# A change to a kernel

A Trainium2 kernel in Tile. Each change is traced through the code before it is run; then its result is given, and at the end why.

## The inputs

From the reference program:

~~~python
D_MODEL = 1024
BATCH = 1
SEQ = 1024
DEPTH = 1
CHUNK = 64
A_HEADS = 8
A_DK = 128
A_DV = 128
A_CONV = 4
A_W = A_HEADS * A_DV
B_HEADS = 16
B_DH = 64
B_W = B_HEADS * B_DH
B_PREV_CHUNKS = 8
B_MAX_REL = 256
B_REL_SIZE = CHUNK - 1 + B_MAX_REL + 1
D_FF = 2816
FFN_CONV = 3
N_BRANCHES = 2
IN_SPLITS = (3 * A_W, 4 * A_W, 4 * A_W + A_HEADS, 4 * A_W + 2 * A_HEADS,
             4 * A_W + 2 * A_HEADS + B_W, 4 * A_W + 2 * A_HEADS + 2 * B_W,
             4 * A_W + 2 * A_HEADS + 3 * B_W)
IN_COLS = 4 * A_W + 2 * A_HEADS + 3 * B_W + N_BRANCHES * D_MODEL
DEEPNORM_ALPHA = (2.0 * DEPTH) ** 0.25
DEEPNORM_BETA = (8.0 * DEPTH) ** -0.25
LN_EPS = 1e-5
RMS_EPS = 1e-6
L2_EPS = 1e-6
NEG_INF = -1e30
kernel_name = "hybrid_deltanet_bandattn_convffn_deepnorm_adaln"
_drawn_inputs = setup_inputs
def setup_inputs(seed: int = 0) -> dict:
    key = jax.random.key(seed)
    ks = jax.random.split(key, 24)
    def nrm(k, shape, scale):
        return jax.random.normal(k, shape, jnp.float32) * scale
    L = DEPTH
    x = nrm(ks[0], (BATCH, SEQ, D_MODEL), 1.0)
    c = nrm(ks[1], (BATCH, D_MODEL), 1.0)
    w_ada = nrm(ks[2], (L, D_MODEL, 6 * D_MODEL), D_MODEL ** -0.5)
    b_ada = nrm(ks[3], (L, 6 * D_MODEL), 0.02)
    w_in = nrm(ks[4], (L, D_MODEL, IN_COLS), D_MODEL ** -0.5)
    b_gate = nrm(ks[5], (L, N_BRANCHES * D_MODEL), 0.1)
    conv_a = nrm(ks[6], (L, A_CONV, 3 * A_W), A_CONV ** -0.5)
    a_log = jnp.log(jax.random.uniform(ks[7], (L, A_HEADS), jnp.float32, minval=1.0, maxval=16.0))
    dt = jnp.exp(jax.random.uniform(ks[8], (L, A_HEADS), jnp.float32,
                                    minval=math.log(1e-3), maxval=math.log(1e-1)))
    dt_bias = dt + jnp.log(-jnp.expm1(-dt))
    norm_a = 1.0 + nrm(ks[9], (L, A_DV), 0.05)
    rel_bias = nrm(ks[10], (L, B_HEADS, B_REL_SIZE), 0.2)
    w_branch_a = nrm(ks[11], (L, A_W, D_MODEL), A_W ** -0.5)
    w_branch_b = nrm(ks[12], (L, B_W, D_MODEL), B_W ** -0.5)
    w_o = nrm(ks[13], (L, D_MODEL, D_MODEL), DEEPNORM_BETA * D_MODEL ** -0.5)
    ln1_g = 1.0 + nrm(ks[14], (L, D_MODEL), 0.05)
    ln1_b = nrm(ks[15], (L, D_MODEL), 0.02)
    w_up = nrm(ks[16], (L, D_MODEL, 2 * D_FF), D_MODEL ** -0.5)
    conv_ffn = nrm(ks[17], (L, FFN_CONV, 2 * D_FF), FFN_CONV ** -0.5)
    b_conv_ffn = nrm(ks[18], (L, 2 * D_FF), 0.02)
    w_down = nrm(ks[19], (L, D_FF, D_MODEL), DEEPNORM_BETA * D_FF ** -0.5)
    ln2_g = 1.0 + nrm(ks[20], (L, D_MODEL), 0.05)
    ln2_b = nrm(ks[21], (L, D_MODEL), 0.02)
    return {"x": x, "c": c, "w_ada": w_ada, "b_ada": b_ada, "w_in": w_in, "b_gate": b_gate,
            "conv_a": conv_a, "a_log": a_log, "dt_bias": dt_bias, "norm_a": norm_a,
            "rel_bias": rel_bias, "w_branch_a": w_branch_a, "w_branch_b": w_branch_b, "w_o": w_o,
            "ln1_g": ln1_g, "ln1_b": ln1_b, "w_up": w_up, "conv_ffn": conv_ffn,
            "b_conv_ffn": b_conv_ffn, "w_down": w_down, "ln2_g": ln2_g, "ln2_b": ln2_b}
def setup_inputs(seed=0):
    import zlib
    import numpy as np
    out = dict(_drawn_inputs(seed))
    spreads = {}
    factors = {'b_ada': 3.365,
     'b_gate': 8.0,
     'norm_a': 6.548,
     'rel_bias': 8.0,
     'ln1_b': 2.762,
     'b_conv_ffn': 8.0,
     'ln2_b': 2.756}
    for name, (base, spread) in spreads.items():
        noise = np.random.default_rng([zlib.crc32(name.encode()), seed]).standard_normal(out[name].shape)
        drawn = base * np.exp(spread * noise) if base else spread * noise
        out[name] = __import__('jax').numpy.asarray(drawn.astype(out[name].dtype))
    for name, factor in factors.items():
        out[name] = (out[name] * factor).astype(out[name].dtype)
    return out
~~~

## The kernel

This version passes the check below. Parts that the changes do not touch are left out, as marked.

~~~python
import math
from contextlib import ExitStack, contextmanager, nullcontext
import concourse.bass as bass
import concourse.tile as tile
from concourse import mybir
from concourse.masks import make_identity
from concourse._compat import with_exitstack
F32 = mybir.dt.float32
F32R = mybir.dt.float32r
AF = mybir.ActivationFunctionType
ALU = mybir.AluOpType
AX = mybir.AxisListType
PSUM = bass.MemoryType.PSUM
DRAM = bass.MemoryType.DRAM
P = 128
S = 1024
D = 1024
NK = 8
NT = 8
HA = 8
HB = 16
ALPHA = 2.0 ** 0.25
LN_EPS = 1e-5
RMS_EPS = 1e-6
L2_EPS = 1e-6
NEG = -1e30
PF = 0
PI = 2000
PT = 2000
PC = 2000
NB = {}
X1D = (5,)
TB = 0
X1L = 6
RB = 3
WB = 3
VJ = 5
GE = ()
H0 = 1
LAG0 = 2
PACC = 1
PTR = 0
G0 = 1
GA = (3, 2, 2, 2, 3, 2, 2, 99)
EP = (4,12)
OL = (1,3,5)
EPP = 1
POM = 1
PO = ((1, 5, 2, 3, 7, 6, 4), (1, 5, 2, 3, 7, 6, 4))
ED = ((4,0),(5,0),(5,1),(6,0))
TO = 1
TP = ()
M7 = (7, 6, 4)
T4P = ()
MS = 6
PWM = ()
PWL = 0
LP = (2,14)
TS = (0,1,2)
PL = (0,1,2,3)
XM = (0,2,4,6,7)
XP = (0,2)
GB = (0, 0, 0, 0, 0, 0, 0, 9)
_T, _E0, _E1 = ([f"{n}{i}" for i in range(m)] for n, m in (("T", 4), ("A", 7), ("B", 7)))
def _at(group, step_, n, first=0):
    return tuple((group, first + step_ * i) for i in range(n))
OB = (*_T, *_E0[0::2], *_E1[0:4], *_at("GO", 1024, 4))
MA = (_E1[5], _E1[6], _E0[1], _E0[3], _E0[5], "GT", "SA", "SB")
AT = {
    "wa": (*_E1[0:6], _T[2], _T[3]), "xj": tuple(_E0[2:7]), "h32": (_E1[6], "SA"), "wab": (_E0[0],),
    "acc0": _at("G", 256, 3, 2048), "v0": _at("G", 128, 4, 2816), "rab": _at("G", 0, 1, 3328), "abt": _at("G", 0, 1, 1024),
    "bb": _at("G", 0, 1, 3456), "mc": _at("G", 2, 4, 3472), "work": ("FT",),
    "tri": _at("C", 0, 1), "tt0": _at("C", 0, 1, 256),
    "hbg": _at("C", 0, 1, 512), "beta": _at("C", 0, 1, 528), "gc": _at("C", 0, 1, 592),
    "eg": _at("C", 0, 1, 656), "al": _at("C", 0, 1, 720), "dtb": _at("C", 0, 1, 728),
    "one": _at("C", 0, 1, 736),
    "tmp": tuple(_T), "dT": _at("G", 0, 1), "fa": _at("G", 0, 1, 1024), "dd": _at("G", 512, 2, 2048),
    "xt": _at("G", 256, 2, 3072), "zd": _at("G", 256, 2, 3584),
    "ft": _at("F", 256, 2), "pr": _at("F", 256, 2, 512), "gt": _at("GG", 512, 2),
    "vn": _at("V", 128, 3), "sn": _at("V", 128, 3, 384), "jk": _at("V", 0, 1, 768),
    **{n: (_E0[i], _E1[i]) for i, n in enumerate(("y0", "y1", "am", "at", "kd", "vs", "sz"))},
    "smss": _at("SM", 16, 2), "smtail": _at("SM", 4, 2, 32),
    **{"sm" + n: _at("SM", 8, 2, 40 + 16 * i)
       for i, n in enumerate(("egl", "kss", "rk", "bk", "bkk", "nbe", "eq", "so", "ro"))},
    "v": (*_T, _E1[5], _E1[6]), "qs": (_E0[0], _E0[1], "GT"), "kh": (_E0[2], _E0[3], "SA"),
    "kl": (_E0[4], _E0[5], "SB"), "ob": (_E0[6],), "ph": (_E1[0], _E1[2]), "pl": (_E1[1], _E1[3]), "ph0": ("GT",), "pl0": ("SB",),
    "phx": _at("X", 512, 2), "plx": _at("X", 512, 2, 256),
    "bt": _at("GA", 640, 2), "sb": (*_at("GA", 640, 4, 1280), ("FA", 384)),
    "ot": (("GA", 3840), ("FA", 0)), "mx": _at("FA", 4, 8, 256),
    "gb": _at("GB", 512, 2), "macc": _at("M", 0, 1),
    "st": _at("ST", 12, 2), "mv": _at("ST", 4, 4, 36), "gtb": (_E1[0],), "g1b": (_E1[1],),
    "b1b": (_E1[2],), "r": (_E1[3], ("GL", 0)), "x1": _at("GL", 1024, 2, 1024),
    "h2": _at("GL", 0, 1, 3072),
    "t2": ("T0", "T1", "T2", "T3"), "t3": ("A0", "A2", "A4", "A6"), "t4": ("B5", "B6", "A1", "A3"),
    "tf": _at("TF", 512, 2), "t2f": (*_at("TE", 512, 2), *_at("TO", 512, 2)),
    "wop": ("W3", "W4", "W5", "W6", "W7", "W8", "FT", "B4", "SA"), "wr": ("W0", "W1", "W2", "GT"),
    "ws": _at("S", 512, 2), "u": _at("U", 512, 2), "cc": ("B0", "B1", "B2"),
    "yy": ("B3", ("GF", 0), ("GF", 1024)), "c5": _at("GF", 512, 2, 2048), "u2": _at("GF", 512, 2, 3072),
    "dr": ("W0", "W1", "W2", "GT", "A0", "A2", "A4", "A6", "T0", "T1", "T2", "T3", "B5", "B6", "A1", "A3",
           "FT", "B4", "SA", "W3"),
    "dop": ("W4", "W5", "W6", "W7", "W8", *_at("L", 1024, 6)),
    "ds": (*_at("S", 512, 2), *_at("TA", 512, 2), *_at("GD", 512, 8)),
    "uu": (*_at("UA", 512, 2), *_at("UB", 512, 2)), "gfb": ("B2",),
    "lr": ("FT", "B4", "SA", "W3"),
    "lop": (*_at("L", 1024, 2, 6144), "B3", "W0", "W1", "W2", "GT", "A0", "A2", "A4", "A6", "T0", "T1", "T2", "T3",
            "B5"),
    "gb2": ("W4", "W5"), "sq": ("W6", "W7"), "acc": _at("ACC", 1024, 8), "xr": _at("GD", 1024, 4),
}
RINGS = {"d": (0, 1, 2), "c": (3, 4), "m": (5, 6), "i": (7,), "px": (3,), "pm": (4,),
         "qkv": (0, 1), "s": (5, 6, 2), "s0": (2, 5), "pt0": (6,), "pt": (3, 4), "po": (7,),
         "a": (0, 1), "b": (5, 6, 2), "mod": (7,),
         "wo": (0, 1, 3, 4), "t": (5, 6), "X": (2, 7), "Z": (0, 3), "Y": (1, 4), "V": (5, 6),
         "d0": (0, 1, 2, 3), "d1": (4, 5, 6, 7), "dn": (4, 5, 6, 7, 0, 1, 2, 3)}
class Pool:
    def __init__(self, pool, bufs):
        self.pool, self.bufs, self.count = pool, bufs, {}
    def tile(self, shape, dtype, *, tag, name, bufs=None):
        n = bufs or self.bufs
        i = self.count.get(tag, 0)
        self.count[tag] = i + 1
        return self.pool.tile(shape, dtype, tag=f"{tag}_{i % n}", name=name, bufs=1)
@contextmanager
def open_pool(tc, name, bufs=1, **kw):
    with tc.tile_pool(name=name, bufs=1, reuse_waits="tile", **kw) as p:
        yield Pool(p, bufs)
@with_exitstack
def hybrid_layer(
# ... lines 128 to 132 left out
):
    nc = tc.nc
    PE, DVE, ACT, POOL, SP = nc.tensor, nc.vector, nc.scalar, nc.gpsimd, nc.sync
    dbg = dbg or {}
    def pool(name, **kw):
        return open_pool(tc, name, **kw)
    def dump(key, src):
        if key in dbg:
            SP.dma_start(dbg[key], src)
    def f(ap):
        return ap.bitcast(F32)
    def split(h, l, src, he, le):
        if he is ACT:
            ACT.copy(h, src)
        else:
            he.tensor_copy(h, src)
        return le.tensor_tensor(l, src, f(h), ALU.subtract).ins
    def load_split(h, l, src, he, le, a=1):
        raw = W.tile([P, 1024], F32, tag="raw", bufs=RB, name=nm("raw"))
        SP.dma_start(raw.rearrange("p (a b) -> p a b", a=a) if a > 1 else raw, src)
        split(h, l, raw, he, le)
    def kview(w, c0, n):
        return w[:, c0:c0 + n].rearrange("(k p) n -> p k n", p=P)
    x2, out2 = x[0], out[0]
    w_ada2, w_in2 = w_ada[0], w_in[0]
    w_up2, w_down2, w_o2 = w_up[0], w_down[0], w_o[0]
    wbr = (w_branch_a[0], w_branch_b[0])
    cst = ctx.enter_context(pool("cst"))
    scr = ctx.enter_context(pool("scr", space=DRAM))
    oa_d = scr.tile([NK, P, S], F32, tag="oa_d", name="oa_d")
    ob_d = scr.tile([NK, P, S], F32, tag="ob_d", name="ob_d")
    x1_d = scr.tile([NT, P, D], F32, tag="x1_d", name="x1_d")
    rel_d = scr.tile([HB, P, 768], F32, tag="rel_d", name="rel_d")
    mod_d = scr.tile([1, 4 * D], F32, tag="mod_d", name="mod_d")
    gcum_d = scr.tile([HA, S], F32, tag="gcum_d", name="gcum_d")
    qk_d = scr.tile([2 * NK, P, S], F32, tag="qk_d", name="qk_d")
    gates_d = scr.tile([2 * NK, P, S], F32, tag="gates_d", name="gates_d")
    ident = cst.tile([P, P], F32, tag="ident", name="ident")
    make_identity(nc, ident)
    mhalf = cst.tile([P, 2 * NT], F32, tag="mhalf", name="mhalf")
    POOL.memset(mhalf, -0.5)
    ones = cst.tile([P, P], F32, tag="ones", name="ones")
    DVE.memset(ones, 1.0)
    VO = {"c": 0, "b_ada": 8, "b_gate": 56, "b_ffn": 72, "conv_a": 116, "norm": 212,
          "ln1g": 213, "ln1b": 221, "conv_f": 229}
    vt = cst.tile([P, 361], F32, tag="vt", name="vt")
    def col(key, i):
        return vt[:, VO[key] + i:VO[key] + i + 1]
    uid = [0]
    def nm(s):
        uid[0] += 1
        return f"{s}_{uid[0]}"
    W = ctx.enter_context(pool("W"))
    hpool = ctx.enter_context(pool("hT"))
    hh = hpool.tile([P, NK, S], F32R, tag="hh", name="hh")
    hl = hpool.tile([P, NK, S], F32R, tag="hl", name="hl")
    slots = ctx.enter_context(pool("slots"))
    banks = ctx.enter_context(tc.tile_pool(name="ps", bufs=1, reuse_waits="tile", space=PSUM))
    turn, groups = {}, {}
    def group(key, slot, n, dtype=F32):
        if slot in ("hh", "hl"):
            groups[key] = hpool.tile([P, n], dtype, tag=slot, name=nm(slot))
        else:
            groups[key] = place(slot, [P, n], dtype, slot)
    def place(at, shape, dtype, name):
        if isinstance(at, str):
            if at[0] == "W":
                i = int(at[1:])
                return W.pool.tile(shape, dtype, tag=f"{('raw', 'wh', 'wl')[i // 3]}_{i % 3}", name=nm(name), bufs=1)
            return slots.tile(shape, dtype, tag=at, name=nm(name))
        v = groups[at[0]][:, at[1]:at[1] + math.prod(shape[1:])]
        if len(shape) == 3:
            v = v.rearrange("p (a b) -> p a b", a=shape[1])
        elif len(shape) == 4:
            v = v.rearrange("p (a b c) -> p a b c", a=shape[1], b=shape[2])
        return v
    def step(ring, seq):
        i = turn.get(ring, 0)
        turn[ring] = i + 1
        return seq[i % len(seq)]
    def ring(key, shape, dtype=F32):
        return place(step(key, AT[key]), shape, dtype, key)
    def pbank(name, ring_):
        b = step("ps_" + ring_, RINGS[ring_])
        return banks.tile([P, 512], F32, tag=f"b{b}", name=name, bufs=1)
    def mtile(name, tag="m"):
        return pbank(name, tag)
    def dhalf(name):
        return pbank(name, "d")
    def wblock(src, a, he=ACT, le=POOL):
        wh = W.tile([P, 1024], F32R, tag="wh", bufs=WB, name=nm("wh"))
        wl = W.tile([P, 1024], F32R, tag="wl", bufs=WB, name=nm("wl"))
        load_split(wh, wl, src, he, le, a)
        return (wh.rearrange("p (a b) -> p a b", a=a), wl.rearrange("p (a b) -> p a b", a=a))
    def mm_fm(ps, w, rh, rl, n, ks=range(NK)):
        wh, wl = w
        for k in ks:
            for a, r in ((wh, rh), (wh, rl), (wl, rh)):
                PE.matmul(ps, a[:, k, :], r[k][:, 512 * n:512 * n + 512],
                          start=(k == 0 and a is wh and r is rh),
                          stop=(k == NK - 1 and a is wl))
# ... lines 234 to 239 left out
    POOL.affine_select(out=tri, in_=tri, pattern=[[1, P]], compare_op=ALU.is_ge,
                       fill=0.0, base=0, channel_multiplier=-1)
# ... lines 242 to 245 left out
        POOL.affine_select(out=sl, in_=sl, pattern=[[-1, 8], [1, 32]],
                           compare_op=ALU.not_equal, fill=1.0, base=-8 * q,
                           channel_multiplier=0)
    csil = cst.tile([P, NK], F32, tag="csil", name="csil")
    hbg = ring("hbg", [P, 2 * NK])
    def vectors(o, group, eng=SP):
        v = ring("v0", [P, P])
        r = 0
        for s_ in group:
            n = s_.shape[0]
            eng.dma_start(v[r:r + n, :], s_)
            r += n
        pv = pbank(nm("pv"), "px")
        PE.transpose(pv[:, :r], v[:r, :], ident[:r, :r])
        ACT.copy(vt[:, o:o + r], pv[:, :r])
    def rows(v):
        return v.rearrange("(r p) -> r p", p=P)
# ... lines 263 to 265 left out
    GC = 7 * D + 2 * HA
# ... lines 267 to 279 left out
    def ab_weights():
        raw = ring("rab", [P, NK, 16])
        SP.dma_start(raw, kview(w_in2, 4 * D, 16))
        wab = ring("wab", [P, NK, 32], F32R)
        split(wab[:, :, 0:16], wab[:, :, 16:32], raw, DVE, POOL)
        al = ring("al", [P, HA])
        dtb = ring("dtb", [P, HA])
        SP.dma_start(al, a_log.partition_broadcast(P).rearrange("p o h -> p (o h)"))
        SP.dma_start(dtb, dt_bias.partition_broadcast(P).rearrange("p o h -> p (o h)"))
        ACT.activation(al, al, AF.Exp)
        return wab, al, dtb
# ... lines 291 to 305 left out
    def load_x(j):
        xj = ring("xj", [P, NT, P])
        SP.dma_start(xj, x2[:, j * P:j * P + P].rearrange("(t p) n -> p t n", p=P))
        return xj
    LEAD, LAG = 2, LAG0
    first = {"k": (D, "d", "d"), "g": (GC, "m", "m"), "q": (0, "d", "i")}
    wfirst, pend = {}, {}
    def first_weights(m):
        wfirst[m] = wblock(kview(w_in2, first[m][0], P), NK)
    def dense_chunk(k):
        for m in first:
            if m not in pend:
                pend[m] = [pbank(nm("pfirst"), r) for r in first[m][1:]]
            for n in range(2):
                mm_fm(pend[m][n], wfirst[m], hhk, hlk, n, [k])
# ... lines 321 to 324 left out
    for j in range(NK):
# ... lines 326 to 331 left out
        h32 = ring("h32", [P, S])
        for n in range(2):
            N = slice(512 * n, 512 * n + 512)
# ... lines 335 to 359 left out
    for n in range(2):
        N = slice(512 * n, 512 * n + 512)
        ps = pbank(nm("pabt"), ("pm", "px")[n])[0:32, :]
# ... lines 363 to 370 left out
    def t8(name):
        t_ = work[:, 64 * len(used):64 * len(used) + 64]
        used.append(name)
        return t_.rearrange("p (h t) -> p h t", h=HA)
# ... lines 375 to 383 left out
    ACT.activation(e, e, AF.Exp, scale=-1.0)
# ... lines 385 to 417 left out
    B = [slice(32 * i, 32 * i + 32) for i in range(4)]
    def big(name):
        return ring(name if name in ("y0", "y1", "am", "at", "kd", "vs", "sz") else "tmp", [P, NT, P])
    def flat(t_):
        return t_.rearrange("p t d -> p (t d)")
    def mbank(name, tag="m"):
        return mtile(nm(name), tag).rearrange("p (t d) -> p t d", t=4)
    def sm(name, n=NT):
        return ring("sm" + name, [P, n])
    def rsq(v, key, n=NT):
        r_ = sm("r" + key, n)
        POOL.tensor_tensor(r_, v, mhalf[:, 0:n], ALU.pow)
        return r_
    def halves(name, col0, ready=None):
        w = None if ready else wblock(kview(w_in2, col0, P), NK)
        for n in range(2):
            ps = ready[n] if ready else dhalf(nm(name))
            if not ready:
                mm_fm(ps, w, hhk, hlk, n)
            yield n, slice(512 * n, 512 * n + 512), ps
# ... lines 438 to 442 left out
        for n, N, ps in halves("pqkv", ti * P, pend.pop("qkv"[m], None) if h == 0 else None):
# ... lines 444 to 459 left out
    def sumsq(dst, src, junk=None):
        if junk is None:
            junk = ring("jk", [P, P])
        ACT.activation(junk, src, AF.Square, accum_out=dst)
    def stage_k(h):
# ... lines 465 to 472 left out
        ACT.activation(flat(mm), flat(mm), AF.Exp, scale=-1.0)
# ... lines 474 to 510 left out
        fa_d = scr.tile([4, NT, 32, 32], F32, tag="fa_d", bufs=2, name=nm("fa_d"))
        c["ft_d"] = scr.tile([4, NT, 32, 32], F32, tag="ft_d", bufs=2, name=nm("ft_d"))
# ... lines 513 to 523 left out
    def stage_q(h, c):
# ... lines 525 to 529 left out
        for g in range(2):
            G = slice(4 * g, 4 * g + 4)
# ... lines 532 to 559 left out
        for n, N, ps in halves("pz", 3 * D + h * P):
# ... lines 561 to 576 left out
    def stage_inverse(h, c):
        am = c["am"]
        B0, B1, B2, B3 = B
        lo_, hi_ = slice(0, 64), slice(64, P)
        for g in range(2):
            G = slice(4 * g, 4 * g + 4)
# ... lines 583 to 660 left out
            DVE.scalar_tensor_tensor(szg, flat(pt_), col("norm", 0), szg,
                                     ALU.mult, ALU.mult)
# ... lines 663 to 670 left out
    def qk_block(i):
        for n, N, ps in halves("pqk", Q0 + i * P):
            gt_ = ring("gt", [P, 512])
            ACT.copy(gt_, ps)
            SP.dma_start(qk_d[i][:, N], gt_)
    def late_qk_block(i):
        w = wblock(kview(w_in2, Q0 + i * P, P), NK)
        raw = W.tile([P, S], F32, tag="raw", bufs=RB, name=nm("raw"))
        for n in range(2):
            ps = pbank(nm("pqk"), "qkv")
            mm_fm(ps, w, hhk, hlk, n)
            N = slice(512 * n, 512 * n + 512)
            ACT.copy(raw[:, N], ps)
            SP.dma_start(qk_d[i][:, N], raw[:, N])
    def gate_block(j):
        if isinstance(j, tuple):
            return qk_block(j[0])
        for n, N, ps in halves("pgt", GC + j * P, pend.pop("g", None)):
            gt_ = ring("gt", [P, 512])
            ACT.activation(gt_, ps, AF.Tanh, bias=hbg[:, j:j + 1], scale=0.5)
            SP.dma_start(gates_d[j][:, N], gt_)
    macc = [None]
    def mod_rows(i):
# ... lines 694 to 697 left out
        for k0 in range(4 * (i % 2), 4 * (i % 2) + 4, 2):
            rv = W.tile([P, 2, 512], F32, tag="raw", bufs=RB, name=nm("raw"))
# ... lines 700 to 718 left out
    def some_gates(n):
        for _, j in zip(range(n), gates):
            gate_block(j)
# ... lines 722 to 724 left out
    last = None
    for h in range(HA):
        ORD = "sigKq"
# ... lines 728 to 750 left out
        last = cs[h]["last"]
# ... lines 752 to 754 left out
    def qk_proj(c0, p):
        if (c0 - Q0) // P + p in EP + LP:
            raw = W.tile([P, S], F32, tag="raw", bufs=RB, name=nm("raw"))
# ... lines 758 to 771 left out
    def v_proj(g):
# ... lines 773 to 776 left out
        for t in range(NT):
# ... lines 778 to 784 left out
            for q in range(2):
                dst = vts[q][t // 4][:, t % 4]
                src = ps[:, P * q:P * q + P].rearrange("p (e d) -> p e d", e=2)
                ACT.copy(dst[:, :, 0:64], src)
                DVE.tensor_tensor(dst[:, :, 64:P], src, f(dst[:, :, 0:64]), ALU.subtract)
        return vts
    def attention(h, qs_, khh, kll, vt_, ob):
# ... lines 792 to 798 left out
        for ts in ((0, 1), (2, 3), (4,), (5,), (6,), (7,)) if z else ((0, 1), (2, 3), (4, 5), (6, 7)):
            t0 = ts[0]
            pts = {}
            for t in ts:
# ... lines 803 to 809 left out
                for i in range(nb):
# ... lines 811 to 815 left out
                    DVE.tensor_tensor_reduce(
# ... lines 817 to 819 left out
                        mx[:, i:i + 1])
                ACT.activation(sb[:, 0:n], sb[:, 0:n], AF.Exp, bias=mx[:, nb - 1:nb], scale=-1.0,
                               accum_out=mx[:, 2:3])
                DVE.reciprocal(mx[:, 3:4], mx[:, 2:3])
                POOL.tensor_scalar(sb[:, 0:n], sb[:, 0:n], mx[:, 3:4], 0.0, ALU.mult, ALU.add)
                pts[t] = (j0, sb)
            blocks = [(j, t) for j in range(max(0, t0 - 4), ts[-1] + 1) for t in ts if t - 4 <= j <= t]
            js = sorted(set(j for j, _ in blocks),
                        key=lambda j: -sum(1 for b in blocks if b[0] == j))
            blocks.sort(key=lambda b: (-js.index(b[0]), b[1]))
            pieces = [[ring("ph" + z, [P, 8, P], F32R), ring("pl" + z, [P, 8, P], F32R)]]
            if len(blocks) > 8:
                pieces.append([ring("phx", [P, 2, P], F32R), ring("plx", [P, 2, P], F32R)])
            for b0 in range(0, len(blocks), 4):
                bl = blocks[b0:b0 + 4]
# ... lines 835 to 839 left out
                B = slice(b0 % 8, b0 % 8 + len(bl))
                ACT.copy(ph[:, B, :], pp)
                DVE.tensor_tensor(pl[:, B, :], pp, f(ph[:, B, :]), ALU.subtract)
            po = pbank(nm("po"), "po")
            for ji, j in enumerate(js):
                idx = [i for i, b in enumerate(blocks) if b[0] == j]
                q0 = (blocks[idx[0]][1] - t0) * P
                n = len(idx) * P
                o = idx[0] % 8
# ... lines 849 to 857 left out
            ACT.copy(tmp[a0:a0 + 64, :], po[b0:b0 + 64, 0:n])
            DVE.tensor_tensor(ob[a0:a0 + 64, P * t0:P * t0 + n], po[a0:a0 + 64, 0:n],
                              tmp[a0:a0 + 64, :], ALU.add)
    group("GA", "G", 4096)
    group("FA", "FT", 1024)
    group("X", _E1[4], 1024, F32R)
    vts = None
    for p in range(HB // 2):
# ... lines 866 to 870 left out
        for sl, ps in qk_proj(Q0, p):
            for e in range(2):
                a, b = (0, 64) if e == 0 else (64, 0)
                ACT.activation(qh[e][a:a + 64, sl], ps[a:a + 64, :], AF.Copy, scale=0.125)
                DVE.scalar_tensor_tensor(qh[e][b:b + 64, sl], ps[a:a + 64, :], 0.125,
                                         f(qh[e][a:a + 64, sl]), ALU.mult, ALU.subtract)
        for sl, ps in qk_proj(Q0 + D, p):
            for e in range(2):
                E = slice(64 * e, 64 * e + 64)
                for d_ in (64 * e, 64 - 64 * e):
                    ACT.copy(kh_[e][d_:d_ + 64, sl], ps[E, :])
                    (POOL if p + NK in EP + LP and (EPP == 2 or EPP == 1 and d_ == 64 * e) else DVE).tensor_tensor(
                        kl_[e][d_:d_ + 64, sl], ps[E, :], f(kh_[e][E, sl]), ALU.subtract)
        ob = ring("ob", [P, S])
        for e in range(2):
# ... lines 886 to 893 left out
    group("GO", "G", 4096, F32R)
    group("M", _E1[4], 1024)
    group("GB", "FT", 1024)
    group("ST", "ST", 52)
    ma = [place(o, [P, S], F32, "ma") for o in MA]
    obh, obl = ([place(o, [P, S], F32R, "ob") for o in OB[i::2]] for i in range(2))
    oahk = [oah[:, k, :] for k in range(NK)]
    oalk = [oal[:, k, :] for k in range(NK)]
    for k in range(NK):
        load_split(oahk[k], oalk[k], oa_d[k], ACT, POOL if k in OL else DVE)
    wo = []
    for br in range(2):
        if br == 1:
            mh, ml = (t_.rearrange("p k s -> p (k s)").rearrange("p (t k q) -> p t k q", t=NT, k=NK)
                      for t_ in (hh, hl))
        rh, rl = ((oahk, oalk), (obh, obl))[br]
        for j in range(NK):
            w = wblock(kview(wbr[br], j * P, P), NK)
            for n in range(2):
                N = slice(512 * n, 512 * n + 512)
                ps = pbank(nm("pbr"), "ab"[br])
                for k in range(NK):
                    for a, r in ((w[0], rh), (w[0], rl), (w[1], rh)):
                        PE.matmul(ps, a[:, k, :], r[k][:, N],
                                  start=(k == 0 and a is w[0] and r is rh),
                                  stop=(k == NK - 1 and a is w[1]))
                gt_ = ma[j][:, N] if br == 0 else ring("gb", [P, 512])
                SP.dma_start(gt_, gates_d[br * NK + j][:, N])
                if br == 0:
                    DVE.scalar_tensor_tensor(gt_, gt_, 1.0, ps, ALU.add, ALU.mult)
                else:
                    DVE.scalar_tensor_tensor(gt_, gt_, 1.0, ps, ALU.add, ALU.mult)
                    POOL.tensor_tensor(gt_, gt_, ma[j][:, N], ALU.add)
                    T4 = slice(4 * n, 4 * n + 4)
                    split(mh[:, T4, j, :], ml[:, T4, j, :],
                          gt_.rearrange("p (t q) -> p t q", t=4), ACT, DVE)
                    if "merged" in dbg:
                        SP.dma_start(dbg["merged"][j * P:j * P + P, N], gt_)
            if br == 0:
                for k in {5: (0, 1), 6: (2, 3, 4), 7: (5, 6, 7)}.get(j, ()):
                    load_split(obh[k], obl[k], ob_d[k], ACT, DVE)
            if br == 1 and (j % 2 == 1 or j == NK - 1):
                for k in ([j // 2] if j < NK - 1 else range(3, NK)):
                    at_ = MA[2 * k:2 * k + 2] if k < 4 else OB[2 * k - 8:2 * k - 6]
                    a, b = (place(o, [P, D], F32R, "wo") for o in at_)
                    load_split(a, b, w_o2[k * P:k * P + P, :], ACT, DVE)
                    wo.append((a, b))
    def bcast(key, src):
        t_ = ring(key, [P, D])
        SP.dma_start(t_, src.partition_broadcast(P).rearrange("p o n -> p (o n)"))
        return t_
    mark = {}
    def stats(halves):
        st_ = ring("st", [P, 2, 6])
        for i, v in enumerate(halves):
            DVE.bn_stats(st_[:, i, :], v)
        mv = ring("mv", [P, 4])
        DVE.bn_aggr(mv[:, 0:2], st_)
        mark["stats"] = DVE.tensor_scalar(mv[:, 2:3], mv[:, 1:2], LN_EPS, None, ALU.add).ins
        mark["pow"] = POOL.tensor_tensor(mv[:, 2:3], mv[:, 2:3], mhalf[:, 0:1], ALU.pow).ins
        return mv
    def norm(r, n_out, cuts):
        mv = stats([r[:, 0:512], r[:, 512:1024]])
        mark["norm"] = DVE.scalar_tensor_tensor(mv[:, 3:4], mv[:, 0:1], -1.0, mv[:, 2:3],
                                                ALU.mult, ALU.mult).ins
        for N in cuts:
            ACT.activation(n_out[:, N], r[:, N], AF.Identity, bias=mv[:, 3:4], scale=mv[:, 2:3])
    group("GL", "G", 4096)
    gtb = bcast("gtb", mod_d[:, 0:D])
    g1b = bcast("g1b", ln1_g)
    b1b = bcast("b1b", ln1_b)
    DVE.tensor_scalar(gtb, gtb, 0.5, None, ALU.mult)
    for v in (g1b, b1b):
        DVE.tensor_scalar(v, v, ALPHA, None, ALU.mult)
    def mix(t):
        ps = [pbank(nm("pwo"), "wo") for _ in range(2)]
        for n_, k in [(n, k) for n in ((0,), (1,)) for k in range(NK)] if t >= MS else [((0, 1), k) for k in range(NK)]:
            for a, b in ((mh, 0), (mh, 1), (ml, 0)):
                for n in n_:
                    PE.matmul(ps[n], a[:, t, k, :], wo[k][b][:, 512 * n:512 * n + 512],
                              start=(k == 0 and a is mh and b == 0),
                              stop=(k == NK - 1 and a is ml))
        return ps
    ps, nxt = mix(0), mix(1)
    mrow = ring("macc", [P, P])[0:16, :]
    SP.dma_start(mrow, mod_d[:, D:3 * D].rearrange("o (r p) -> (o r) p", p=P))
    pmr = pbank("pmr", "t")
    PE.transpose(pmr[:, 0:16], mrow, ident[0:16, 0:16])
    aff = cst.tile([P, 24], F32, tag="aff", name="aff")
    g1f, b1f, s1 = aff[:, 0:8], aff[:, 8:16], aff[:, 16:24]
    g1c, b1c = vt[:, VO["ln1g"]:VO["ln1g"] + 8], vt[:, VO["ln1b"]:VO["ln1b"] + 8]
    DVE.tensor_scalar(s1, pmr[:, 8:16], 1.0, None, ALU.add)
    DVE.tensor_tensor(g1f, s1, g1c, ALU.mult)
    DVE.tensor_tensor(b1f, s1, b1c, ALU.mult)
    DVE.tensor_tensor(b1f, pmr[:, 0:8], b1f, ALU.add)
    late, t2f = [], []
    group("TE", "FT", 1024)
    group("TO", "B4", 1024)
    for t in range(NT):
        if 0 < t < NT - 1:
            nxt = mix(t + 1)
        r = ring("r", [P, D])
        SP.dma_start(r, x2[t * P:t * P + P, :])
        m_ = ring("x1", [P, D])
        for n in range(2):
            N = slice(512 * n, 512 * n + 512)
            DVE.tensor_tensor(m_[:, N], ps[n], gtb[:, N], ALU.mult)
            if t >= MS:
                DVE.scalar_tensor_tensor(r[:, N], r[:, N], ALPHA, m_[:, N], ALU.mult, ALU.add)
        if t < MS:
            DVE.scalar_tensor_tensor(r, r, ALPHA, m_, ALU.mult, ALU.add)
        norm(r, r, [slice(0, 512), slice(512, 1024)] if t >= MS else [slice(0, 1024)])
        def store_x1(t=t, r=r, m_=m_):
            POOL.tensor_tensor(m_, r, g1b, ALU.mult)
            (DVE if t in X1D else POOL).tensor_tensor(m_, m_, b1b, ALU.add)
            SP.dma_start(x1_d[t], m_)
        if t < X1L:
            store_x1()
        else:
            late.append(store_x1)
        h32 = ring("h2", [P, NK, P])
        for g in range(2):
            G4 = slice(4 * g, 4 * g + 4)
            pn = pbank(nm("pn"), "t")
            for k in range(4):
                tr = PE.transpose(pn[:, k * P:k * P + P], r[:, (4 * g + k) * P:(4 * g + k + 1) * P], ident)
            for k in range(4):
                q = 4 * g + k
                ACT.activation(h32[:, q, :], pn[:, k * P:k * P + P], AF.Identity,
                               bias=b1f[:, q:q + 1], scale=g1f[:, q:q + 1])
            if t >= 4 and g == 0:
                for part in (mh, ml):
                    DVE.tensor_tensor(h32[:, G4], h32[:, G4], f(part[:, t - 4, G4]), ALU.subtract)
            if t == NT - 1:
                last = split(mh[:, t, G4], ml[:, t, G4], h32[:, G4], ACT, DVE)
        if t < NT - 1:
            split(mh[:, t], ml[:, t], h32, DVE, DVE)
        if t >= 4:
            t2f.append(ring("t2f", [P, 4, P]))
            (DVE if t % 2 or t == 6 else POOL).tensor_tensor(t2f[-1], h32[:, 4:8], h32[:, 0:4], ALU.subtract)
        ps = nxt
    OPS = {1: ("A11", "B11"), 2: ("A12", "B21"), 3: ("S4", "B22"), 4: ("A22", "T4"),
           5: ("S1", "T1"), 6: ("S2", "T2"), 7: ("S3", "T3")}
    ADD, SUB = ALU.add, ALU.subtract
    NP = 22
    g_d = scr.tile([NP, P, S], F32, tag="g_d", name="g_d")
    hb = {}
    for n, T, k0 in (("B11", 0, 0), ("B21", 0, 4), ("T1", 4, 0), ("B22", 4, 4)):
        hb[n] = [[a[:, T:T + 4, k0 + k, :] for k in range(4)] for a in (mh, ml)]
    group("TF", "SA", 1024)
    tu = {}
# ... lines 1045 to 1047 left out
    BLOCKS = ((0, 0), (0, 1), (2, 0), (2, 1)) if TO == 0 else ((0, 0), (2, 0), (0, 1), (2, 1))
    def part(v, T, k0, t0, a):
        return f((mh, ml)[v][:, T + t0:T + t0 + 2, k0 + 2 * a:k0 + 2 * a + 2, :]).rearrange(
            "p t k q -> p k t q")
    def put(n, src, t0, a):
        h, l = (tu[n][v][a].rearrange("p k (t q) -> p k t q", q=P)[:, :, t0:t0 + 2] for v in range(2))
        split(h, l, src, ACT, POOL if n in TP else DVE)
    def build(what, t0, a):
        t2 = groups["TO" if t0 else "TE"].rearrange("p (t k q) -> p t k q", t=2, k=4)[
            :, :, 2 * a:2 * a + 2].rearrange("p t k q -> p k t q")
        if what == "T2":
            put("T2", t2, t0, a)
        elif what == "T3":
            t3 = ring("tf", [P, 2, 2, P])
            DVE.tensor_tensor(t3, t2, part(0, 0, 0, t0, a), SUB)
            DVE.tensor_tensor(t3, t3, part(1, 0, 0, t0, a), SUB)
            put("T3", t3, t0, a)
        else:
            e = POOL if t0 + a in T4P else DVE
            e.tensor_tensor(t2, part(0, 0, 4, t0, a), t2, SUB)
            e.tensor_tensor(t2, t2, part(1, 0, 4, t0, a), ADD)
            put("T4", t2, t0, a)
    if TO == 0:
        todo = [(w, *b_) for b_ in BLOCKS for w in ("T2", "T3", "T4")]
    elif TO == 1:
        todo = [(w, *b_) for w in ("T3", "T2", "T4") for b_ in BLOCKS]
    else:
        todo = [(w, *b_) for w in ("T2", "T3", "T4") for b_ in BLOCKS]
    for i, (w, t0, a) in enumerate(todo):
        with tc.issue_after(mark["norm"] if (t0 + a < TB if TO == 0 else i < TB) else last), tc.issue_after(mark["pow"]):
            build(w, t0, a)
    group("S", "A5", 1024)
    group("U", "SB", 1024)
    group("GF", "G", 4096)
    class Up:
        def __init__(self, p):
            self.p, self.done, self.ps = p, {}, {}
            self.g, self.v = (ring("wr", [P, NK, P]) for _ in range(2))
            for t_, m in ((self.g, 0), (self.v, 1)):
                SP.dma_start(t_, kview(w_up2, (m * NP + p) * P, P))
            self.s = None
        def sums(self, two):
            if self.s is None:
                self.s = ring("ws", [P, 4, P])
                DVE.tensor_tensor(self.s, self.v[:, 0:4], self.v[:, 4:8], ADD)
                self.two = False
            if two and not self.two:
                DVE.tensor_tensor(self.s, self.s, self.g[:, 0:4], SUB)
                self.two = True
            return self.s
        def operand(self, n):
# ... lines 1099 to 1115 left out
            o = ring("wop", [P, 2, 4, P], F32R)
            split(o[:, 0], o[:, 1], src, ACT, DVE)
            return o
        def product(self, m):
            bank = {1: "X", 2: "X", 5: "Z", 3: "Z", 7: "V", 4: "V", 6: "Y"}[m]
            new = bank not in self.ps
            if new:
                self.ps[bank] = pbank(nm("pup"), bank)
            ps = self.ps[bank]
            a, b = self.operand(OPS[m][0]), hb[OPS[m][1]]
            for k in range(4):
                for u, v in ((0, 0), (0, 1), (1, 0)):
                    PE.matmul(ps, a[:, u, k, :], b[v][k], start=(new and k == 0 and u == 0 and v == 0),
                              stop=(k == 3 and u == 1), skip_group_check=not new)
            if not hasattr(self, "c"):
                self.c = [None, None]
            getattr(self, f"after{m}")(ps)
        def row(self, m):
            if self.c[m] is None:
                self.c[m] = ring("cc", [P, S])
            return self.c[m]
        def after1(self, ps):
            self.u = ring("u", [P, 512])
            ACT.copy(self.u, ps)
            self.total()
        def after6(self, ps):
            self.y = ps
            self.total()
        def total(self):
            if hasattr(self, "u") and hasattr(self, "y"):
                self.t = ring("u2", [P, 512])
                DVE.tensor_tensor(self.t, self.y, self.u, ADD)
                for fn in self.done.values():
                    fn()
        def later(self, key, fn):
            if hasattr(self, "t"):
                fn()
            else:
                self.done[key] = fn
        def after5(self, ps):
            self.c5 = ring("c5", [P, 512])
            ACT.copy(self.c5, ps)
        def after7(self, ps):
            o = self.row(1)[:, 512:]
            DVE.tensor_tensor(o, ps, self.c5, ADD)
            self.later(7, lambda: POOL.tensor_tensor(o, o, self.t, ADD))
        def after2(self, ps):
            ACT.copy(self.row(0)[:, 0:512], ps)
        def after3(self, ps):
            self.later(3, lambda: DVE.tensor_tensor(self.row(0)[:, 512:], ps, self.t, ADD))
        def after4(self, ps):
            self.later(4, lambda: DVE.tensor_tensor(self.row(1)[:, 0:512], ps, self.t, ADD))
        def finish(self):
            ys = []
            for m in range(2):
                ti, cc = m * NP + self.p, self.c[m]
                y = ring("yy", [P, S])
                ACT.activation(y, cc, AF.Identity, bias=col("b_ffn", ti), scale=col("conv_f", 2 * 44 + ti))
                for tap in (1, 0):
                    d = 2 - tap
                    DVE.scalar_tensor_tensor(y[:, d:], cc[:, :S - d], col("conv_f", tap * 44 + ti), y[:, d:],
                                             ALU.mult, ALU.add)
                if m == 0:
                    ACT.activation(y, y, AF.Silu)
                ys.append(y)
            DVE.tensor_tensor(ys[1], ys[1], ys[0], ALU.mult)
            SP.dma_start(g_d[self.p], ys[1])
            if "g" in dbg:
                SP.dma_start(dbg["g"][self.p * P:self.p * P + P, :], ys[1])
    ups = [Up(0), Up(1)]
    for m in (1, 2, 5, 3):
        for u in ups:
            with tc.issue_after(tr.ins) if m == 2 and u is ups[1] else nullcontext():
                with tc.issue_after(mark["pow"]) if m in PWM else nullcontext():
                    u.product(m)
    for u in ups:
        for m in M7:
            u.product(m)
        u.finish()
        for fn in late:
            with tc.issue_after(mark["pow"]) if PWL else nullcontext():
                fn()
        late = []
    for p in range(2, NP):
        u = Up(p)
        for m in (1, 5, 7, 6, 2, 3, 4) if p < NP - 1 else (5, 1, 7, 6, 4, 2, 3):
            u.product(m)
        u.finish()
    group("GD", "G", 4096)
    group("L", "hl", 8192, F32R)
    group("TA", "SB", 1024)
    group("ACC", "hh", 8192)
    group("UA", "B0", 1024)
    group("UB", "B1", 1024)
    group("S", "A5", 1024)
    gfb = bcast("gfb", mod_d[:, 3 * D:4 * D])
    acc = [ring("acc", [P, D]) for _ in range(NT)]
    uu = [ring("uu", [P, 512]) for _ in range(4)]
    lo_, hi_ = slice(0, 512), slice(512, 1024)
    def load_g(p, to="dr"):
        t_ = ring(to, [P, S])
        SP.dma_start(t_, g_d[p])
        return t_
    def load_w(p, to="dr"):
        t_ = ring(to, [P, D])
        SP.dma_start(t_, w_down2[p * P:p * P + P, :])
        return t_
    class Down:
        def __init__(self, q):
            self.q, self.one, self.two, self.seen = q, {}, {}, set()
        def load(self, i):
            if i == 0:
                self.ga, self.wa = load_g(2 * self.q), load_w(2 * self.q)
            else:
                self.gb, self.wb = load_g(2 * self.q + 1), load_w(2 * self.q + 1)
        def sums(self, side, two):
            if side not in self.one:
                o = self.one[side] = ring("ds", [P, 512])
                if side == "S":
                    DVE.tensor_tensor(o, self.ga[:, hi_], self.gb[:, hi_], ADD)
                else:
                    DVE.tensor_tensor(o, self.wa[:, hi_], self.wa[:, lo_], SUB)
            o = self.one[side]
            if two and side not in self.two:
                t_ = self.two[side] = o if side + "1" in self.seen else ring("ds", [P, 512])
                if side == "S":
                    DVE.tensor_tensor(t_, o, self.ga[:, lo_], SUB)
                else:
                    DVE.tensor_tensor(t_, self.wb[:, hi_], o, SUB)
            return self.two[side] if two else o
        def operand(self, n):
# ... lines 1247 to 1258 left out
            o = ring("dop", [P, 2, 512], F32R)
            split(o[:, 0], o[:, 1], src, ACT, DVE)
            return o
    phases = [5, 4]
    q0, begun = 0, set()
    for pi, nq in enumerate(phases):
# ... lines 1265 to 1271 left out
        for m in (1, 5, 2, 3, 6, 7, 4) if end else (1, 5, 2, 3, 7, 6, 4):
# ... lines 1273 to 1283 left out
            for i in range(4):
                ps = sets[s_][i]
                if m in (1, 6):
                    if pi == 0 and m == 1:
                        ACT.copy(uu[i], ps)
                    else:
                        DVE.tensor_tensor(uu[i], uu[i], ps, ADD)
                else:
                    at_ = {2: (i, 0), 3: (i, 1), 4: (4 + i, 0), 5: (4 + i, 1), 7: (4 + i, 1)}[m]
                    o = acc[at_[0]][:, (lo_, hi_)[at_[1]]]
                    if at_ in begun:
                        DVE.tensor_tensor(o, o, ps, ADD)
                    else:
                        ACT.copy(o, ps)
                        begun.add(at_)
            if end and m == 6:
                for o, i in [(acc[i][:, hi_], i) for i in range(4)] + [
                        (acc[4 + i][:, h], i) for i in range(4) for h in (lo_, hi_)]:
                    (DVE if o is None else POOL).tensor_tensor(o, o, uu[i], ADD)
    ops = []
    for p in range(2 * q0, NP):
# ... lines 1305 to 1307 left out
        for src in (g, w):
            h, l = (ring("lop", [P, S], F32R) for _ in range(2))
            split(h, l, src, ACT, DVE)
            pair.append((h, l))
        ops.append(pair)
    gb2 = [bcast("gb2", src) for src in (ln2_g, ln2_b)]
    for t in range(NT):
        x1 = ring("xr", [P, D])
        SP.dma_start(x1, x1_d[t])
        (DVE if t in XM else POOL).tensor_tensor(acc[t], acc[t], gfb, ALU.mult)
        (POOL if t in XP else DVE).tensor_tensor(acc[t], acc[t], x1, ADD)
    for t in range(NT):
        T = slice(t * P, t * P + P)
        a_ = acc[t]
        for n in range(2):
            N = slice(512 * n, 512 * n + 512)
# ... lines 1324 to 1335 left out
        if t < NT - 1:
# ... lines 1337 to 1342 left out
            for n in range(2):
                N = slice(512 * n, 512 * n + 512)
# ... lines 1345 to 1348 left out
        else:
            mv = stats([a_[:, 0:512], a_[:, 512:1024]])
            for n in range(2):
                N = slice(512 * n, 512 * n + 512)
# ... lines 1353 to 1357 left out
def prep(inputs):
    import numpy as np
    r = dict(inputs)
    r["rel_bias"] = np.ascontiguousarray(
        np.pad(np.asarray(inputs["rel_bias"])[:, :, ::-1], ((0, 0), (0, 0), (383, 64)), mode="edge"))
    return r
_INS = ['x', 'c', 'w_ada', 'b_ada', 'w_in', 'b_gate', 'conv_a', 'a_log', 'dt_bias', 'norm_a',
        'rel_bias', 'w_branch_a', 'w_branch_b', 'w_o', 'ln1_g', 'ln1_b', 'w_up', 'conv_ffn',
        'b_conv_ffn', 'w_down', 'ln2_g', 'ln2_b']
_OUTS = [((1, 1024, 1024), 'float32')]
def kernel(**inputs):
# ... lines 1369 to 1376 left out
    for name in _INS:
        a = _np.ascontiguousarray(inputs[name])
        arrays[f"in_{name}_dram"] = a
        args.append(nc.dram_tensor(f"in_{name}_dram", a.shape, _mybir.dt.from_np(a.dtype), kind="ExternalInput").ap())
    for i, (shape, dtype) in enumerate(_OUTS):
        dt = _mybir.dt.from_np(_np.dtype(dtype))
        args.append(nc.dram_tensor(f"out_{i}_dram", shape, dt, kind="ExternalOutput").ap())
# ... lines 1384 to 1389 left out
~~~

## The check

Each version is built for the chip and then run in the instruction-level simulator with its race detector on. The run must end, and the outputs must be finite and agree with the reference within bounds. A version can fail by a data race, a semaphore race, a deadlock, NaN or inf, wrong values, a read of memory that it has not written, or a refusal by the build. The simulator fills memory that was never written with NaN and refuses most reads of bytes that still belong to an earlier tile. Tile gives a tile its slot at its first write; tiles of one tag take their slots in the order in which the code first writes them, while other ready work may be reordered; a deadlock over slots is found when the kernel is built.

## Change 1, to the kernel above

~~~diff
--- before.py
+++ after.py
@@ -88,14 +88,14 @@
     "bt": _at("GA", 640, 2), "sb": (*_at("GA", 640, 4, 1280), ("FA", 384)),
     "ot": (("GA", 3840), ("FA", 0)), "mx": _at("FA", 4, 8, 256),
     "gb": _at("GB", 512, 2), "macc": _at("M", 0, 1),
-    "st": _at("ST", 12, 2), "mv": _at("ST", 4, 4, 36), "gtb": (_E1[0],), "g1b": (_E1[1],),
+    "st": _at("ST", 12, 2), "mv": _at("ST", 4, 4, 36), "gtb": (MA[0],), "g1b": (_E1[1],),
     "b1b": (_E1[2],), "r": (_E1[3], ("GL", 0)), "x1": _at("GL", 1024, 2, 1024),
     "h2": _at("GL", 0, 1, 3072),
     "t2": ("T0", "T1", "T2", "T3"), "t3": ("A0", "A2", "A4", "A6"), "t4": ("B5", "B6", "A1", "A3"),
     "tf": _at("TF", 512, 2), "t2f": (*_at("TE", 512, 2), *_at("TO", 512, 2)),
     "wop": ("W3", "W4", "W5", "W6", "W7", "W8", "FT", "B4", "SA"), "wr": ("W0", "W1", "W2", "GT"),
-    "ws": _at("S", 512, 2), "u": _at("U", 512, 2), "cc": ("B0", "B1", "B2"),
-    "yy": ("B3", ("GF", 0), ("GF", 1024)), "c5": _at("GF", 512, 2, 2048), "u2": _at("GF", 512, 2, 3072),
+    "ws": _at("S", 512, 2), "u": _at("U", 512, 2), "cc": ("B0", ("GL", 1024), "B1"),
+    "yy": ("B3", "B2", ("GL", 0)), "c5": _at("GL", 512, 2, 3072), "u2": _at("GL", 512, 2, 2048),
     "dr": ("W0", "W1", "W2", "GT", "A0", "A2", "A4", "A6", "T0", "T1", "T2", "T3", "B5", "B6", "A1", "A3",
            "FT", "B4", "SA", "W3"),
     "dop": ("W4", "W5", "W6", "W7", "W8", *_at("L", 1024, 6)),
@@ -901,6 +901,10 @@
     oalk = [oal[:, k, :] for k in range(NK)]
     for k in range(NK):
         load_split(oahk[k], oalk[k], oa_d[k], ACT, POOL if k in OL else DVE)
+    def bcast(key, src):
+        t_ = ring(key, [P, D])
+        SP.dma_start(t_, src.partition_broadcast(P).rearrange("p o n -> p (o n)"))
+        return t_
     wo = []
     for br in range(2):
         if br == 1:
@@ -932,16 +936,17 @@
             if br == 0:
                 for k in {5: (0, 1), 6: (2, 3, 4), 7: (5, 6, 7)}.get(j, ()):
                     load_split(obh[k], obl[k], ob_d[k], ACT, DVE)
-            if br == 1 and (j % 2 == 1 or j == NK - 1):
-                for k in ([j // 2] if j < NK - 1 else range(3, NK)):
-                    at_ = MA[2 * k:2 * k + 2] if k < 4 else OB[2 * k - 8:2 * k - 6]
-                    a, b = (place(o, [P, D], F32R, "wo") for o in at_)
-                    load_split(a, b, w_o2[k * P:k * P + P, :], ACT, DVE)
+            if br == 1 and j == 0:
+                gtb = bcast("gtb", mod_d[:, 0:D])
+                DVE.tensor_scalar(gtb, gtb, 0.5, None, ALU.mult)
+            if br == 1 and j and (j % 2 == 0 or j == NK - 1):
+                for k in ([j // 2 - 1] if j < NK - 1 else range(3, NK)):
+                    a, b = (place(o, [P, D], F32R, "wo") for o in (*MA[1:], *OB[:9])[2 * k:2 * k + 2])
+                    raw = W.tile([P, D], F32, tag="raw", bufs=RB, name=nm("raw"))
+                    SP.dma_start(raw, w_o2[k * P:k * P + P, :])
+                    DVE.tensor_tensor(raw, raw, gtb, ALU.mult)
+                    split(a, b, raw, ACT, DVE)
                     wo.append((a, b))
-    def bcast(key, src):
-        t_ = ring(key, [P, D])
-        SP.dma_start(t_, src.partition_broadcast(P).rearrange("p o n -> p (o n)"))
-        return t_
     mark = {}
     def stats(halves):
         st_ = ring("st", [P, 2, 6])
@@ -959,10 +964,8 @@
         for N in cuts:
             ACT.activation(n_out[:, N], r[:, N], AF.Identity, bias=mv[:, 3:4], scale=mv[:, 2:3])
     group("GL", "G", 4096)
-    gtb = bcast("gtb", mod_d[:, 0:D])
     g1b = bcast("g1b", ln1_g)
     b1b = bcast("b1b", ln1_b)
-    DVE.tensor_scalar(gtb, gtb, 0.5, None, ALU.mult)
     for v in (g1b, b1b):
         DVE.tensor_scalar(v, v, ALPHA, None, ALU.mult)
     def mix(t):
@@ -994,24 +997,23 @@
             nxt = mix(t + 1)
         r = ring("r", [P, D])
         SP.dma_start(r, x2[t * P:t * P + P, :])
-        m_ = ring("x1", [P, D])
+        m_ = ring("x1", [P, D]) if t < X1L else r
         for n in range(2):
             N = slice(512 * n, 512 * n + 512)
-            DVE.tensor_tensor(m_[:, N], ps[n], gtb[:, N], ALU.mult)
-            if t >= MS:
-                DVE.scalar_tensor_tensor(r[:, N], r[:, N], ALPHA, m_[:, N], ALU.mult, ALU.add)
-        if t < MS:
-            DVE.scalar_tensor_tensor(r, r, ALPHA, m_, ALU.mult, ALU.add)
+            DVE.scalar_tensor_tensor(r[:, N], r[:, N], ALPHA, ps[n], ALU.mult, ALU.add)
         norm(r, r, [slice(0, 512), slice(512, 1024)] if t >= MS else [slice(0, 1024)])
         def store_x1(t=t, r=r, m_=m_):
-            POOL.tensor_tensor(m_, r, g1b, ALU.mult)
-            (DVE if t in X1D else POOL).tensor_tensor(m_, m_, b1b, ALU.add)
+            (DVE if t >= X1L else POOL).tensor_tensor(m_, r, g1b, ALU.mult)
+            (DVE if t in X1D or t >= X1L else POOL).tensor_tensor(m_, m_, b1b, ALU.add)
             SP.dma_start(x1_d[t], m_)
-        if t < X1L:
+        if t < NT - 1 and t < X1L:
             store_x1()
-        else:
-            late.append(store_x1)
         h32 = ring("h2", [P, NK, P])
+        if t == NT - 1:
+            b11 = place("W8", [P, 4, P], F32, "b11")
+            for q in range(4):
+                DVE.scalar_tensor_tensor(b11[:, q], f(mh[:, 3, q]), b1f[:, q:q + 1], f(ml[:, 3, q]),
+                                         ALU.subtract, ALU.add)
         for g in range(2):
             G4 = slice(4 * g, 4 * g + 4)
             pn = pbank(nm("pn"), "t")
@@ -1019,15 +1021,23 @@
                 tr = PE.transpose(pn[:, k * P:k * P + P], r[:, (4 * g + k) * P:(4 * g + k + 1) * P], ident)
             for k in range(4):
                 q = 4 * g + k
-                ACT.activation(h32[:, q, :], pn[:, k * P:k * P + P], AF.Identity,
-                               bias=b1f[:, q:q + 1], scale=g1f[:, q:q + 1])
-            if t >= 4 and g == 0:
+                if t == NT - 1 and g == 0:
+                    DVE.scalar_tensor_tensor(h32[:, q, :], pn[:, k * P:k * P + P], g1f[:, q:q + 1], b11[:, q],
+                                             ALU.mult, ALU.subtract)
+                else:
+                    ACT.activation(h32[:, q, :], pn[:, k * P:k * P + P], AF.Identity,
+                                   bias=b1f[:, q:q + 1], scale=g1f[:, q:q + 1])
+            if 4 <= t < NT - 1 and g == 0:
                 for part in (mh, ml):
                     DVE.tensor_tensor(h32[:, G4], h32[:, G4], f(part[:, t - 4, G4]), ALU.subtract)
             if t == NT - 1:
                 last = split(mh[:, t, G4], ml[:, t, G4], h32[:, G4], ACT, DVE)
         if t < NT - 1:
-            split(mh[:, t], ml[:, t], h32, DVE, DVE)
+            split(mh[:, t], ml[:, t], h32, ACT, DVE)
+            if t >= X1L:
+                store_x1()
+        else:
+            late.append(store_x1)
         if t >= 4:
             t2f.append(ring("t2f", [P, 4, P]))
             (DVE if t % 2 or t == 6 else POOL).tensor_tensor(t2f[-1], h32[:, 4:8], h32[:, 0:4], ALU.subtract)
@@ -1074,11 +1084,13 @@
     else:
         todo = [(w, *b_) for w in ("T2", "T3", "T4") for b_ in BLOCKS]
     for i, (w, t0, a) in enumerate(todo):
-        with tc.issue_after(mark["norm"] if (t0 + a < TB if TO == 0 else i < TB) else last), tc.issue_after(mark["pow"]):
+        with tc.issue_after(last if t0 else mark["stats"]):
             build(w, t0, a)
+        if i == 5:
+            with tc.issue_after(last):
+                late[0]()
     group("S", "A5", 1024)
     group("U", "SB", 1024)
-    group("GF", "G", 4096)
     class Up:
         def __init__(self, p):
             self.p, self.done, self.ps = p, {}, {}
@@ -1186,16 +1198,12 @@
     for m in (1, 2, 5, 3):
         for u in ups:
             with tc.issue_after(tr.ins) if m == 2 and u is ups[1] else nullcontext():
-                with tc.issue_after(mark["pow"]) if m in PWM else nullcontext():
+                with tc.issue_after(mark["stats"]) if m > 2 else nullcontext():
                     u.product(m)
     for u in ups:
         for m in M7:
             u.product(m)
         u.finish()
-        for fn in late:
-            with tc.issue_after(mark["pow"]) if PWL else nullcontext():
-                fn()
-        late = []
     for p in range(2, NP):
         u = Up(p)
         for m in (1, 5, 7, 6, 2, 3, 4) if p < NP - 1 else (5, 1, 7, 6, 4, 2, 3):
~~~

### Trace

1. Hunks in order.
- `AT`: `gtb` moves from B0 to `MA[0]` = B5. `cc` becomes B0, GL[1024:2048], B1. `yy` becomes B3, B2, GL[0:1024]. `c5` becomes GL[3072:4096] and `u2` GL[2048:3072], two halves each.
- `bcast` is defined earlier.
- Branch-1 loop: `gtb` is loaded after j=0. The `wo` loads fall at j=2, 4, 6, 7, in `(*MA[1:], *OB[:9])`, and are multiplied by `gtb` in `raw`.
- The old `bcast` and `gtb` lines go.
- t loop: `m_` is `r` for t >= 6. `gtb` is no longer applied to `ps`. The stores move, and `b11` appears in W8 (tag `wl_2`).
- PE transposes stay; the t=7, g=0 evacuation goes to DVE. The split uses ACT.
- `todo`: new `issue_after` edges, and `late[0]()` at i == 5.
- `group("GF", ...)` goes. In the Up loop the edge is on `mark["stats"]`, and the `late` loop goes.

2. Slots of `wo`. MA = B5, B6, A1, A3, A5, GT, SA, SB. `OB[:9]` = T0..T3, A0, A2, A4, A6, B0. The list has 7 + 9 = 16 entries, enough for eight pairs.
- k=0: B6, A1, placed after j=2. Their `ma[1]` and `ma[2]` are last read by `POOL.tensor_tensor(gt_, gt_, ma[j][:, N], ALU.add)` at j=1 and j=2.
- k=1: A3, A5 after j=4 (`ma[3]`, `ma[4]`). k=2: GT, SA after j=6 (`ma[5]`, `ma[6]`).
- k=3 at j=7: SB (`ma[7]`) and T0 (`obh[0]`). k=4..7: T1/T2, T3/A0, A2/A4, A6/B0. All held `obh`/`obl`, last read by the j=7 matmuls, which precede the placement.
- `j and (j % 2 == 0 ...)` gives k = 0, 1, 2, then `range(3, 8)`, so all eight are appended in order.

No old tile is accessed after its successor's first write, so no slot waits on itself.

3. Is `gtb` in B5 safe? `ma[0]` in B5 is last read at j=0, n=1, and `bcast` follows in the code. Its last reader is the k=7 multiply at j=7. The next user of B5 is `t4`, whose data is `put` much later. The source is `mod_d[:, 0:D]`. The body of `mod_rows` is left out, and the calls are not all printed; `mod_d` is a Tile tile, so a store earlier in program order is waited on. The read moves up only within the merge phase, where the printed lines contain no store to `mod_d`.

4. Is the arithmetic the same? Before: `r*ALPHA + (merged @ wo)*gtb`. `gtb` is a row over output columns, repeated on every partition, and `raw` is `[P, D]` with output columns on the free axis. Scaling `raw` column-wise therefore commutes with the sum over k. The factor 0.5 is applied before the first multiply, since `DVE.tensor_scalar(gtb, gtb, 0.5, ...)` precedes j=2. Then `scalar_tensor_tensor(r[:, N], r[:, N], ALPHA, ps[n], mult, add)` has one PSUM input, which the Trainium skill's PSUM page allows for VectorE. The multiply on `raw` is fp32 in SBUF, and `split` still writes F32R halves.

5. In-place stores. For t=0..5, `m_` alternates GL 1024 and GL 2048, written only by `store_x1`. For t=6, `r` is B3 and `m_` is `r`. Would the store destroy `r` before the transposes? `store_x1()` for t=6 stands after both g passes and the split, so the write comes after those PE reads in program order and Tile holds it. For t=7, `r` is GL 0, and `late[0]()` runs inside `todo`, also after the transposes. The closure binds t, r and m_ as defaults. `late[0]` is called once, since `todo` has 12 items and i reaches 5. All eight rows of `x1_d` are stored: 0..5 early, 6 after its split, 7 late.

6. t=7, first half. Before: `pn*g1f + b1f - mh3 - ml3`. Now `b11 = (mh3 - b1f) + ml3`, and `h32 = pn*g1f - b11`, which is equal. `mh[:, 3, q]` was overwritten with the normalized tile at t=3, and q covers 0..3 as g=0 does. The old subtraction is skipped at t=7 by `4 <= t < NT - 1`, so it is not applied twice. Operands: `pn` is the only PSUM tensor; the pointer scalars are `[P, 1]` SBUF columns. All operands start at partition 0, so the quadrant hang of the VectorE page does not arise.

7. `b11` in W8. `int("8") // 3` = 2 and 8 % 3 = 2, so the tag is `wl_2`; 2 KiB inside a 4 KiB slot. The preceding `wl` blocks are consumed by the branch matmuls. The next W8 tile is the sixth `wop`: u0m1 W3, u1m1 W4, u0m2 W5, u1m2 W6, u0m5 W7, u1m5 W8. It comes later in the code than the last read of `b11`, so the wait points backwards.

8. GL shared by two phases. The group is never replaced until `group("GD", "G", 4096)`, which follows every `finish`. First trips:
- u0m2 writes `row(0)` in B0, held by `wo[7][1]`, last read by `mix(7)` at t=6.
- u1m2 writes GL[1024:2048], where `x1` of t=4 lay; its SP store reads that view of the same tile, so the write waits.
- `c5` of u0 is GL[3072:3584] and of u1 GL[3584:4096], where `h32` of t=7 lay; its readers (split, `t2f`) are earlier.
- `u2` covers GL[2048:3072], formerly `x1` of t=5.
- u0m7 takes B1, holding `g1b`; u0.finish takes B3 (r of t=6), then B2 (`b1b`). The last reader of both vectors is `late[0]`, now ahead of the Ups.
- u1m7 wraps to B0 after u0.finish. u1.finish takes GL 0, holding `r` of t=7, whose DMA is earlier, then B3.

A middle trip, p=2: the fifth `cc` is GL 1024, last read by u1.finish as its row 0. The last, p=21, ends before GD, UA (B0), UB (B1) and `gfb` (B2) are made. None of the printed lines names GF after its group is gone; `operand` is partly left out and no guess is made about it.

9. Does a new `issue_after` point forward? `last` and `mark["stats"]` are DVE instructions of t=7, traced before `todo` and the Ups. The edges bind DVE instructions only, to earlier ones. Dropping the `norm` and `pow` edges removes NoSync ordering; data waits for `t2f`, `mh` and `ml` stay with Tile. Could a t0=0 build read unfinished data? It reads TE (t=4, 5), `mh[:, 0:2]` and `ml[:, 0:2]`, written earlier and tracked. T4 rewrites `t2` in place, and with TO = 1 it follows T3 and T2 for each block.

10. `split(mh[:, t], ..., ACT, DVE)`: ACT copies fp32 to F32R as elsewhere. `mh[:, t]` was last read by `mix(t)`, traced earlier, so that hazard is tracked.

11. Weighing. The riskiest new access is the reuse of GL 0, B1 and B2 by `yy` and `cc` while the t=7 store still needs `r`, `g1b` and `b1b`. It is closed by `late[0]()` standing inside `todo`, ahead of `ups`. Slot waits all point backwards in program order and the algebra agrees. The forecast is a pass; the residue lies in unprinted lines.

Verdict before the run: it passes the check (chance of passing: 85 in 100).

### Result

The version passed the check.

## Why change 1 passed

A near version deadlocked:

~~~text
DeadlockException: Deadlock detected!
Tile dr_2157_17350 (needed by I-17351, InstDMACopy from kernel.py::1230) is waiting for a slot of tag 'T1_0' of pool 'slots' (bufs=1); all of that tag's slots are held by t2_1782_14257.
Tile dr_2159_17354 (needed by I-17355, InstDMACopy from kernel.py::1230) is waiting for a slot of tag 'T3_0' of pool 'slots' (bufs=1); all of that tag's slots are held by t2_1784_14259.
Tile cc_1806_14384 (needed by I-14385, InstTensorCopy from kernel.py::1172) is waiting for a slot of tag 'B1_0' of pool 'slots' (bufs=1); all of that tag's slots are held by g1b_1739_13557.
[cut]
~~~

From that version to this one (the hunks that bear on the fault; one other is left out):

~~~diff
--- before.py
+++ after.py
@@ -95,6 +95,6 @@
     "tf": _at("TF", 512, 2), "t2f": (*_at("TE", 512, 2), *_at("TO", 512, 2)),
     "wop": ("W3", "W4", "W5", "W6", "W7", "W8", "FT", "B4", "SA"), "wr": ("W0", "W1", "W2", "GT"),
-    "ws": _at("S", 512, 2), "u": _at("U", 512, 2), "cc": ("B0", "B1", "B2"),
-    "yy": (("GL", 1024), "B3", ("GL", 0)), "c5": _at("GL", 512, 2, 3072), "u2": _at("GL", 512, 2, 2048),
+    "ws": _at("S", 512, 2), "u": _at("U", 512, 2), "cc": ("B0", ("GL", 1024), "B1"),
+    "yy": ("B3", "B2", ("GL", 0)), "c5": _at("GL", 512, 2, 3072), "u2": _at("GL", 512, 2, 2048),
     "dr": ("W0", "W1", "W2", "GT", "A0", "A2", "A4", "A6", "T0", "T1", "T2", "T3", "B5", "B6", "A1", "A3",
            "FT", "B4", "SA", "W3"),
@@ -1004,11 +1004,9 @@
         norm(r, r, [slice(0, 512), slice(512, 1024)] if t >= MS else [slice(0, 1024)])
         def store_x1(t=t, r=r, m_=m_):
-            POOL.tensor_tensor(m_, r, g1b, ALU.mult)
-            (DVE if t in X1D else POOL).tensor_tensor(m_, m_, b1b, ALU.add)
+            (DVE if t >= X1L else POOL).tensor_tensor(m_, r, g1b, ALU.mult)
+            (DVE if t in X1D or t >= X1L else POOL).tensor_tensor(m_, m_, b1b, ALU.add)
             SP.dma_start(x1_d[t], m_)
-        if t < X1L:
+        if t < NT - 1 and t < X1L:
             store_x1()
-        else:
-            late.append(store_x1)
         h32 = ring("h2", [P, NK, P])
         if t == NT - 1:
@@ -1037,4 +1035,8 @@
         if t < NT - 1:
             split(mh[:, t], ml[:, t], h32, ACT, DVE)
+            if t >= X1L:
+                store_x1()
+        else:
+            late.append(store_x1)
         if t >= 4:
             t2f.append(ring("t2f", [P, 4, P]))
@@ -1083,6 +1085,9 @@
         todo = [(w, *b_) for w in ("T2", "T3", "T4") for b_ in BLOCKS]
     for i, (w, t0, a) in enumerate(todo):
-        with tc.issue_after(last if t0 else mark["norm"]):
+        with tc.issue_after(last if t0 else mark["stats"]):
             build(w, t0, a)
+        if i == 5:
+            with tc.issue_after(last):
+                late[0]()
     group("S", "A5", 1024)
     group("U", "SB", 1024)
@@ -1166,7 +1171,5 @@
             o = self.row(1)[:, 512:]
             DVE.tensor_tensor(o, ps, self.c5, ADD)
-            def add():
-                self.c21 = POOL.tensor_tensor(o, o, self.t, ADD).ins
-            self.later(7, add)
+            self.later(7, lambda: POOL.tensor_tensor(o, o, self.t, ADD))
         def after2(self, ps):
             ACT.copy(self.row(0)[:, 0:512], ps)
@@ -1202,8 +1205,4 @@
             u.product(m)
         u.finish()
-        for fn in late:
-            with tc.issue_after(u.c21):
-                fn()
-        late = []
     for p in range(2, NP):
         u = Up(p)
~~~

The tightest place is the reuse of B1 and B2. `g1b` and `b1b` stay there until the t=7 `store_x1` has read them, yet the first Up products need the slots: in this version the third `cc` tile takes B1 (`row(1)` of the first Up) and its second `yy` takes B2. `late[0]()` stands inside the `todo` loop, under `issue_after(last)`, ahead of `ups`. Its readers therefore wait on nothing from an Up, and both slots free themselves.

The near version shows what that placement prevents. Its `cc` was `("B0", "B1", "B2")`, so the second Up's m=2 row needed B1 and the first Up's `row(1)` needed B2. Its late stores ran after `u.finish()` under `tc.issue_after(u.c21)`, where `c21` is the POOL add that writes that same `row(1)`. So `b1b` is freed only by stores held behind `c21`, while `c21` needs the slot of `b1b`: a cycle by the code. The message names the B1 half, `cc_1806_14384` waiting on `g1b_1739_13557`. The B2 wait is not in the printed part, so its role is likely. The `dr` waits on T1 and T3 are likely downstream.

The rule: a slot goes to a tile at its first write, as the check says, after the old tile's last access, read or write.

On a chip. No chip run of this version is shown, and a pass in the simulator leaves that open.

The trace in hindsight. The forecast was right. Step 8 decided it, with step 11: it walked the `cc` and `yy` rings and named `late[0]()` ahead of the Ups as the last reader of `g1b` and `b1b`, which is the point where the near version broke. Recounted: `wo` has 16 slots, `todo` has 12 items, the third `cc` is B1 and the fifth is GL 1024. One sentence of step 9 is false: with `TB = 0` and `TO = 1` the old code never took the `norm` edge, so the t0 = 0 builds exchange `last` for `mark["stats"]`. The old `pow` edge around `build` bound nothing, since with `TP = ()` and `T4P = ()` no build instruction runs on POOL, and `PWM = ()` and `PWL = 0` kept the other `pow` edges off. The verdict does not rest on that sentence. Step 3 rested on the left-out `mod_rows` and its unprinted calls, and the `wop` count in step 7 on the partly left-out `operand`; the pass settles both for the simulator.

To carry over. When a store is deferred past a phase that reuses the slots of its operands, check that nothing it is ordered behind needs one of those slots first.
